# A change to a kernel

A Trainium2 kernel in raw Bass. Each change is traced through the code before it is run; then its result is given, and at the end why.

## The inputs

From the reference program:

~~~python
D_MODEL = 1024
BATCH = 1
SEQ = 256
DEPTH = 2
N_MIXERS = 2
N_EVEN = (DEPTH + 1) // 2
N_ODD = DEPTH // 2
N_MOD = 6
POOL_WINDOWS = (2, 4, 8, 16)
N_POOL_GROUPS = len(POOL_WINDOWS)
POOL_GROUP_DIM = D_MODEL // N_POOL_GROUPS
N_HEADS = 8
HEAD_DIM = D_MODEL // (2 * N_HEADS)
V_HEAD_DIM = 2 * HEAD_DIM
LAMBDA_VEC_INIT_STD = 0.1
N_BUCKETS = 32
MAX_DISTANCE = 128
Q_BLOCK = 128
D_FF = ((8 * D_MODEL // 3 + 255) // 256) * 256
N_EXPERTS = 8
TOP_K = 2
D_FF_EXPERT = 7 * D_MODEL // 2
EPS = 1e-6
kernel_name = "hybrid_pool_diffattn_moe_trunk"
_drawn_inputs = setup_inputs
def setup_inputs(seed: int = 0) -> dict:
    key = jax.random.key(seed)
    ks = jax.random.split(key, 17)
    f32 = jnp.float32
    D = D_MODEL
    nrm = lambda k, shape, fan_in: jax.random.normal(k, shape, f32) * (fan_in ** -0.5)
    return {
        "x": jax.random.normal(ks[0], (BATCH, SEQ, D), f32),
        "c": jax.random.normal(ks[1], (BATCH, D), f32),
        "w_mod": nrm(ks[2], (DEPTH, D, N_MOD * D), D) * 0.5,
        "b_mod": 0.01 * jax.random.normal(ks[3], (DEPTH, N_MOD * D), f32),
        "norm_g": 1.0 + 0.05 * jax.random.normal(ks[4], (DEPTH, 4, D), f32),
        "pool_w": nrm(ks[5], (N_EVEN, N_POOL_GROUPS, POOL_GROUP_DIM, POOL_GROUP_DIM), POOL_GROUP_DIM),
        "pool_scale": 1.0 + 0.1 * jax.random.normal(ks[6], (N_EVEN, D), f32),
        "w_qkv": nrm(ks[7], (N_ODD, D, 3 * D), D),
        "w_o": nrm(ks[8], (N_ODD, D, D), D),
        "subln_g": 1.0 + 0.05 * jax.random.normal(ks[9], (N_ODD, V_HEAD_DIM), f32),
        "lambda_vecs": LAMBDA_VEC_INIT_STD * jax.random.normal(ks[10], (N_ODD, 4, HEAD_DIM), f32),
        "rel_bias": 0.5 * jax.random.normal(ks[11], (N_BUCKETS, N_HEADS), f32),
        "ffn_w_gu": nrm(ks[12], (N_EVEN, D, 2 * D_FF), D),
        "ffn_w_down": nrm(ks[13], (N_EVEN, D_FF, D), D_FF),
        "w_router": nrm(ks[14], (N_ODD, D, N_EXPERTS), D),
        "moe_w_gu": nrm(ks[15], (N_ODD, N_EXPERTS, D, 2 * D_FF_EXPERT), D),
        "moe_w_down": nrm(ks[16], (N_ODD, N_EXPERTS, D_FF_EXPERT, D), D_FF_EXPERT),
    }
def setup_inputs(seed=0):
    import zlib
    import numpy as np
    out = dict(_drawn_inputs(seed))
    spreads = {}
    factors = {}
    for name, (base, spread) in spreads.items():
        noise = np.random.default_rng([zlib.crc32(name.encode()), seed]).standard_normal(out[name].shape)
        drawn = base * np.exp(spread * noise) if base else spread * noise
        out[name] = __import__('jax').numpy.asarray(drawn.astype(out[name].dtype))
    for name, factor in factors.items():
        out[name] = (out[name] * factor).astype(out[name].dtype)
    return out
~~~

## The kernel

This version passes the check below. Parts that the changes do not touch are left out, as marked.

~~~python
import math
from contextlib import ExitStack
import numpy as np
import concourse.bass as bass
from concourse import mybir
from concourse.alu_op_type import AluOpType as ALU
ACT = mybir.ActivationFunctionType
AX_X = mybir.AxisListType.X
F32 = mybir.dt.float32
F32R = mybir.dt.float32r
BF16 = mybir.dt.bfloat16
I32 = mybir.dt.int32
U32 = mybir.dt.uint32
P = 128
D = 1024
S = 256
T = S // P
KC = D // P
# ... lines 19 to 30 left out
RAW = 6
SPL = 3
UNIT = 2048
FC = 256
NCF = FF // FC
# ... lines 36 to 49 stand in the diff
TAIL_MODS = [[(0, 5, 0), (0, 5, 1), (0, 5, 2)], [(0, 5, 3), (1, 3, 0), (1, 3, 1)]]
QKV_MODS = [[(1, 3, 2), (1, 3, 3)], [(1, 4, 0), (1, 4, 1)], [(1, 4, 2), (1, 4, 3)], [(1, 5, 0), (1, 5, 1)],
            [(1, 5, 2), (1, 5, 3)], []]
R_FFN, Q_FFN = len(HEAD), 0
TURN_MODS = sum(len(m) for m in LOOP_MODS)
TURN_UNITS = 3 * LOOP_STEPS + TURN_MODS
assert TURN_UNITS % RAW == 0 and 3 * LOOP_STEPS % SPL == 0
# ... lines 57 to 69 left out
R_GROUP = [R_QKV + 2 * g + sum(len(m) for m in QKV_MODS[:g]) for g in range(6)]
# ... lines 71 to 75 left out
assert EXPERT_UNITS % RAW == 0 and EXPERT_UNITS % MRING == 0
ROW = [[0, 1, 2, 3, 4, 5], [6, 0, 1, 2, 3, 4]]
ROW_ORDER = [[2, 5], [1, 0, 2, 3, 4, 5]]
ROW_BANK = [[None, None, 0, None, None, 2], [2, 0, 0, 2, 0, 6]]
ROW_GAIN = {1: 0, 2: 1, 4: 2, 5: 3}
def gain_loads(i):
# ... lines 82 to 88 stand in the diff
def shape_constants():
    consts = np.zeros((P, 5, P), np.float32)
    consts[:, 0] = np.eye(P)
    consts[:, 1] = 1.0
    consts[:, 2] = np.triu(np.ones((P, P)), 1)
# ... lines 94 to 96 left out
    for g, w in enumerate(WINDOWS):
# ... lines 98 to 114 left out
def build_trunk(nc, x, c, w_mod, b_mod, norm_g, pool_w, pool_scale, w_qkv, w_o, subln_g, lambda_vecs,
# ... lines 116 to 118 left out
    h_dram = nc.dram_tensor("expert_input", (S, D), F32, kind="Internal").ap()
    acc_dram = [nc.dram_tensor(f"expert_sum{i}", (S + P, D), F32, kind="Internal").ap() for i in range(2)]
    with ExitStack() as ctx:
        def sb(name, shape, dt=F32):
            return ctx.enter_context(nc.sbuf_tensor(name, shape, dt))
        def sem(name):
            return ctx.enter_context(nc.semaphore(name))
# ... lines 126 to 128 left out
        raw = sb("raw", [P, RAW, UNIT])
# ... lines 130 to 139 left out
        subln = sb("subln", [P, P])
        zeros = sb("zeros", [P, P], BF16)
        wr = sb("wr", [P, KC, NE])
        silu_c = sb("silu_c", [P, KC])
# ... lines 144 to 146 left out
        lam = sb("lam", [P, 4])
# ... lines 148 to 157 left out
        cols = sb("cols", [P, 8, KC])
        modc = sb("modc", [P, 5, KC])
        ident, ones, before, slots, reverse = (consts[:, i, :] for i in range(5))
# ... lines 161 to 181 left out
        rows = early("rows", [P, 7, D])
        scr = early("scr", [P, 6 * D])
        ysb = early("ysb", [P, T, D])
        gain = early("gain", [P, 2, D])
# ... lines 186 to 188 left out
        sb("row4", [P, D])
        whx1 = sb("whx1", [P, UNIT], F32R)
        whx2 = sb("whx2", [P, UNIT], F32R)
        sb("scr_rest", [P, 4 * D])
# ... lines 193 to 196 left out
        pool_m = scr[:, 0:4 * 384].rearrange("p (g s) -> p g s", g=4)
        poolw = scr[:, 1536:3584].rearrange("p (g c e) -> p g c e", g=4, c=2)
        onehot = scr[0:N_BUCKETS, 3584:3840]
        relb = scr[0:N_BUCKETS, 3840:3848]
        bias_row = scr[0:NH, 3848:3848 + S + P]
        lamv = scr[:, 4352:4608].rearrange("p (v d) -> p v d", v=4)
# ... lines 203 to 210 stand in the diff
        ht32 = scr[:, 0:2048].rearrange("p (k s) -> p k s", k=KC)
        moe_out = scr[:, 2048:4096].rearrange("p (t d) -> p t d", t=T)
        y_e = scr[:, 4096:5120]
        hg = hs[:, 0, :]
        pooled_t = ysb[:, :, :].rearrange("p t (k s) -> p (t k) s", s=S)
        bias_t = ysb[:, :, :].rearrange("p t (k s) -> p (t k) s", s=S)
        att_s = [tmp[:, 768 * b:768 * b + 768].rearrange("p (c k) -> p c k", c=2) for b in range(3)]
        att_at = [gain[:, 0, 384 * b:384 * b + 384] for b in range(2)]
        junk = gain[:, 0, 768:1024].rearrange("p (t e) -> p t e", t=T)
        ps = ctx.enter_context(nc.psum_tensor("ps", [P, 8, 512], F32))
        def bank(b, n=512):
            return ps[:, b, 0:n]
        raw_loaded = [sem(f"raw_loaded{i}") for i in range(RAW)]
        hi_ready = sem("hi_ready")
        unit_done = sem("unit_done")
        unit_used = sem("unit_used")
        x_loaded = sem("x_loaded")
        c_loaded = sem("c_loaded")
        consts_loaded = sem("consts_loaded")
        pool_loaded = [sem(f"pool_loaded{i}") for i in range(2)]
        small_loaded = sem("small_loaded")
        lam_loaded = sem("lam_loaded")
        wr_loaded = sem("wr_loaded")
        scale_loaded = sem("scale_loaded")
        gain_loaded = [sem(f"gain_loaded{i}") for i in range(2)]
        bmod_loaded = [sem(f"bmod_loaded{i}") for i in range(4)]
        first_gain_loaded = sem("first_gain_loaded")
# ... lines 238 to 246 stand in the diff
        m1_ps = sem("m1_ps")
        pooled_done = sem("pooled_done")
        ht_v = sem("ht_v")
        rows_zeroed = sem("rows_zeroed")
        zeros_ready = sem("zeros_ready")
        silu_ready = sem("silu_ready")
        gemv = sem("gemv")
        row_ps = sem("row_ps")
        row_done = sem("row_done")
# ... lines 256 to 279 left out
        lam_prod = sem("lam_prod")
        lam_exp = sem("lam_exp")
# ... lines 282 to 337 left out
        def _(sp):
            def load(r, rounds, halves):
                if 3 <= r < RAW:
                    sp.wait_ge(raw_loaded[r - 3], 32)
                if RAW <= r < R_FFN + 2 and HEAD[r - RAW][0] in ON_PE:
                    sp.wait_ge(pe_used, head_rank(r - RAW))
                elif RAW <= r < R_FFN + 2:
                    sp.wait_ge(unit_done, head_rank(r - RAW))
                elif r >= RAW:
                    sp.wait_ge(unit_done, r - RAW + 1 + rounds * RAW)
                dst = raw[:, r % RAW, :]
                for view, src in halves(dst):
                    sp.dma_start(view, src).then_inc(raw_loaded[r % RAW], 16)
            def mod_unit(l, g, pair):
                def halves(dst):
                    for kk in range(2):
                        yield (dst[:, kk * D:(kk + 1) * D],
                               w_mod[l].rearrange("(p k) f -> p k f", k=KC)[:, pair * 2 + kk, g * D:(g + 1) * D])
                return halves
            def gu_unit(w, width, chunk, kh):
                def halves(dst):
                    v = dst.rearrange("p (k g j) -> p k g j", k=4, g=2)
                    src = w.rearrange("(k p) f -> p k f", p=P)
                    for g in range(2):
                        yield v[:, :, g, :], src[:, kh * 4:kh * 4 + 4, bass.ds(chunk * FC + g * width, FC)]
                return halves
            def down_unit(w, chunk):
                def halves(dst):
                    for j in range(2):
                        yield dst[:, j * D:(j + 1) * D], w[bass.ds((chunk * 2 + j) * P, P), :]
                return halves
            def col_unit(w, col, kh):
                def halves(dst):
                    v = dst.rearrange("p (k j) -> p k j", k=4)
                    src = w.rearrange("(k p) f -> p k f", p=P)
                    for i in range(2):
                        yield v[:, 2 * i:2 * i + 2, :], src[:, kh * 4 + 2 * i:kh * 4 + 2 * i + 2, col:col + 512]
                return halves
# ... lines 376 to 385 stand in the diff
                    sp.dma_start(gain[:, 1, :], norm_g[0, 1, :].partition_broadcast(P)).then_inc(first_gain_loaded, 16)
            w_gu, w_dn = ffn_w_gu[0], ffn_w_down[0]
            load(R_FFN, 0, gu_unit(w_gu, FF, 0, 0))
            load(R_FFN + 1, 0, gu_unit(w_gu, FF, 0, 1))
            def ffn_step(s, r, mods, it=0):
                load(r, it * (TURN_UNITS // RAW), gu_unit(w_gu, FF, it * LOOP_STEPS + s + 1, 0))
                load(r + 1, it * (TURN_UNITS // RAW), gu_unit(w_gu, FF, it * LOOP_STEPS + s + 1, 1))
                for i, (l, g, pair) in enumerate(mods):
                    load(r + 2 + i, it * (TURN_UNITS // RAW), mod_unit(l, g, it * 2 + pair))
                load(r + 2 + len(mods), it * (TURN_UNITS // RAW), down_unit(w_dn, it * LOOP_STEPS + s))
            with sp.Fori(0, LOOP_TURNS) as it:
                for s, r, _, mods, _ in FFN_LOOP:
                    ffn_step(s, r, mods, it)
            for s, r, _, mods, _ in FFN_TAIL:
                ffn_step(s, r, mods)
            load(R_LAST_DOWN, 0, down_unit(w_dn, NCF - 1))
            for g in range(6):
                for kh in range(2):
                    load(R_GROUP[g] + kh, 0, col_unit(w_qkv[0], g * 512, kh))
                for i, mod in enumerate(QKV_MODS[g]):
# ... lines 406 to 409 left out
            def experts(ps_no):
# ... lines 411 to 418 left out
                def expert(e, last):
                    rounds = e * (EXPERT_UNITS // RAW)
# ... lines 421 to 441 left out
            sp.wait_ge(stored, 16 * T)
        @block.gpsimd
        def _(pool):
            pool.dma_start(mcol[0:6 * KC, :], b_mod[0, :].rearrange("(r j) -> r j", j=P)).then_inc(mcol_loaded, 16)
            for i in range(2):
# ... lines 447 to 455 stand in the diff
            pool.memset(zeros[:, :], 0.0).then_inc(zeros_ready, 1)
            pool.wait_ge(rows_zeroed, 1)
            pool.dma_start(rows[0:1, 5, :], b_mod[0:1, 5 * D:6 * D]).then_inc(bmod_loaded[1], 16)
            def next_gain(i, before):
                pool.wait_ge(row_done, done_rank(*before))
                pool.dma_start(gain[:, i % 2, :], norm_g[i // 4, i % 4, :].partition_broadcast(P)).then_inc(gain_loaded[i % 2], 16)
            def inverse_roots(i, col):
                for t in range(T):
                    cc = 4 * i + col + t
                    pool.wait_ge(ss_ready, cc + 1)
                    pool.tensor_scalar(ss[:, cc:cc + 1], ss[:, cc:cc + 1], EPS, None, ALU.add).then_inc(ms_ready, 1)
                    pool.wait_ge(ms_ready, cc + 1)
                    pool.tensor_tensor(rstd[:, cc:cc + 1], ss[:, cc:cc + 1], minus_half[:, 0:1], ALU.pow).then_inc(rstd_ready, 1)
            pool.wait_ge(half_ready, 1)
            inverse_roots(0, 0)
            pool.wait_ge(scale_loaded, 16)
            pool.wait_ge(pool_loaded[1], 16)
# ... lines 473 to 479 stand in the diff
            pool.wait_ge(dist_ready, 2)
            pool.dma_start(bias_dram, bias_row).then_inc(dist_stored, 16)
            next_gain(3, (0, 2))
            inverse_roots(0, 2)
            inverse_roots(1, 0)
            pool.memset(rows[:, 0:3, :], 0.0).then_inc(rows_zeroed, 1)
            pool.memset(rows[:, 6, :], 0.0).then_inc(rows_zeroed, 1)
            pool.wait_ge(rows_zeroed, 3)
            pool.dma_start(rows[0:1, 0:3, :], b_mod[1:2, D:4 * D].rearrange("a (g d) -> a g d", d=D)).then_inc(bmod_loaded[2], 16)
            pool.dma_start(rows[0:1, 6, :], b_mod[1:2, 0:D]).then_inc(bmod_loaded[2], 16)
            pool.wait_ge(col_ps, 3)
            pool.memset(rows[:, 3:5, :], 0.0).then_inc(rows_zeroed, 1)
            pool.wait_ge(rows_zeroed, 4)
            pool.dma_start(rows[0:1, 3:5, :], b_mod[1:2, 4 * D:6 * D].rearrange("a (g d) -> a g d", d=D)).then_inc(bmod_loaded[3], 16)
            next_gain(4, (0, 2))
            pool.wait_ge(dist_stored, 16)
            pool.wait_ge(lam_prod, 2)
# ... lines 497 to 519 left out
            def experts(ps_no):
# ... lines 521 to 525 left out
                def scatter(e):
# ... lines 527 to 530 left out
                    pool.indirect_dma_start(acc_dram[ps_no], bass.IndirectOffsetOnAxis(ap=to_token[:, 0:1], axis=0), y_e, None,
                                            compute_op=ALU.add).then_inc(scattered, 16)
# ... lines 533 to 551 left out
        def _(act):
            def high(r, q, rounds=0, qo=0):
                act.wait_ge(raw_loaded[r % RAW], 32 * (r // RAW + 1) + 32 * rounds)
                if q >= SPL - 1:
                    act.wait_ge(unit_used, max(q - SPL + 1, 1) + qo)
                act.activation(whi[:, q % SPL, :], raw[:, r % RAW, :], ACT.Copy).then_inc(hi_ready, 1)
            def square_x(i):
                for t in range(T):
# ... lines 560 to 563 left out
                    act.activation(ysb[:, t, :], xs[:, t, :], ACT.Square, scale=D ** -0.5,
# ... lines 565 to 569 left out
            def high_transposed(i):
                for b in range(4):
                    act.wait_ge(ht_ps, 4 * (i - 1) + b + 1)
                    act.activation(thi[:, 512 * b:512 * b + 512], bank(b), ACT.Copy).then_inc(ht_hi, 1)
            def square_y(i):
                for t in range(T):
# ... lines 576 to 579 left out
                    act.activation(hs[:, t, :].rearrange("p (h d) -> p h d", h=2), ps[:, 4 + 2 * t:6 + 2 * t, :],
                                   ACT.Square, scale=D ** -0.5, accum_out=ss[:, 4 * i + 2 + t:4 * i + 3 + t]).then_inc(ss_ready, 1)
            def finish_shift(l, g):
                act.wait_ge(row_ps, row_rank(l, g))
                b = ROW_BANK[l][g]
# ... lines 585 to 598 stand in the diff
                for k in (2 * b, 2 * b + 1):
                    act.activation(pooled_t[:, k, :], ps[:, 4 + b, (k % 2) * S:(k % 2) * S + S], ACT.Copy,
                                   scale=modc[:, 0, k:k + 1]).then_inc(pooled_ready, 1)
# ... lines 602 to 609 stand in the diff
                for k in (2 * b, 2 * b + 1):
                    act.activation(hv[:, k * S:k * S + S], ps[:, 4 + b, (k % 2) * S:(k % 2) * S + S], ACT.Identity,
                                   scale=modc[:, 2, k:k + 1], bias=modc[:, 3, k:k + 1]).then_inc(ht_v, 1)
            def high_modulated(b):
# ... lines 614 to 627 stand in the diff
                act.activation(sg.rearrange("p (j s) -> p j s", j=2), ps[:, b:b + 2, 0:FC], ACT.Silu).then_inc(f_sg, 1)
                act.wait_ge(f_act, s + 1 + it * LOOP_STEPS)
                act.activation(ahi[:, :], actf, ACT.Copy).then_inc(f_ahi, 1)
            def ffn_step(s, r, q, mods, it=0):
                rounds, qo = it * (TURN_UNITS // RAW), it * 3 * LOOP_STEPS
# ... lines 633 to 636 left out
            with act.Fori(0, LOOP_TURNS) as it:
                for s, r, q, mods, _ in FFN_LOOP:
                    ffn_step(s, r, q, mods, it)
            for s, r, q, mods, _ in FFN_TAIL:
# ... lines 641 to 650 left out
            for b in range(4):
                act.wait_ge(bias_ps, b + 1)
                act.copy(bias_t[:, 2 * b:2 * b + 2, :], bank(4 + b).rearrange("p (h k) -> p h k", h=2)).then_inc(bias_ready, 1)
            high_transposed(2)
            def qkv_out(g):
# ... lines 656 to 661 left out
                act.copy(dst, src).then_inc(qkv_ready, 1)
# ... lines 663 to 675 left out
            def at_copy(h):
                act.wait_ge(at_ps, h + 1)
                act.copy(att_at[h % 2], bank(4 + h % 2, 384)).then_inc(at_ready, 1)
# ... lines 679 to 701 left out
            for b in range(4):
                act.wait_ge(ot_ps, b + 1)
                act.activation(thi[:, 512 * b:512 * b + 512], bank(b), ACT.Copy).then_inc(ot_hi, 1)
# ... lines 705 to 708 left out
            def expert_high(ps_no, m, e=0):
                r, q = R_MOE + ps_no * NE * EXPERT_UNITS + m, Q_MOE + ps_no * NE * EXPERT_UNITS + m
                act.wait_ge(raw_loaded[r % RAW], 32 * (r // RAW + 1) + 32 * (EXPERT_UNITS // RAW) * e)
# ... lines 712 to 719 left out
                act.activation(m_hi[m % MRING], raw[:, r % RAW, :], ACT.Copy).then_inc(hi_ready, 1)
# ... lines 721 to 723 left out
            for b in range(4):
                act.wait_ge(ht_ps, 4 * 2 + b + 1)
                act.copy(ht32[:, 2 * b:2 * b + 2, :], bank(b).rearrange("p (k s) -> p k s", k=2)).then_inc(ht32_ready, 1)
            act.preload_act_table(ACT.Exp)
            act.wait_ge(top_ready, 1)
            act.activation(w2[:, 0:2], diff, ACT.Exp).then_inc(e2_ready, 1)
# ... lines 730 to 732 left out
            def experts(ps_no):
                q0, j0, n0 = Q_MOE + ps_no * NE * EXPERT_UNITS, ps_no * NE, ps_no * NE * NCE
                b0 = ps_no * (NE - 1)
                def gathered_high(j):
                    for b in range(2):
                        act.wait_ge(g_ps, 2 * j + b + 1)
                        act.activation(thi[:, 512 * b:512 * b + 512], bank(2 + b), ACT.Copy).then_inc(g_hi, 1)
                def act_high(n):
                    act.wait_ge(e_at, n + 1)
                    act.activation(ahi[:, :], bank(6), ACT.Copy).then_inc(e_ahi, 1)
                def silu(c, used):
                    act.wait_ge(unit_used, used)
                    act.activation(sg, bank(2 * (c % 2)), ACT.Silu).then_inc(e_sg, 1)
                def expert(e, first, last):
                    for c in range(NCE):
# ... lines 748 to 756 left out
                        if c == 3 and last:
                            act.wait_ge(selt_ps, ps_no + 1)
                            act.copy(selg_t, bank(7, S)).then_inc(selt_ready, 1)
# ... lines 760 to 790 left out
            for t in range(T):
                act.wait_ge(gated, T * 3 + t + 1)
                act.activation(hs[:, t, :], moe_out[:, t, :], ACT.Square, scale=D ** -0.5,
                               accum_out=ss[:, 14 + t:15 + t]).then_inc(ss_ready, 1)
        @block.vector
        def _(dve):
# ... lines 797 to 801 left out
            def low(r, q, rounds=0, qo=0):
                dve.wait_ge(hi_ready, q + 1 + qo)
                dve.tensor_tensor(wlo[:, q % SPL, :], raw[:, r % RAW, :], whi[:, q % SPL, :].bitcast(F32),
                                  ALU.subtract).then_inc(unit_done, 1)
            def low_from(dst, src, hi_part, sem_out):
                dve.tensor_tensor(dst, src, hi_part.bitcast(F32), ALU.subtract).then_inc(sem_out, 1)
            def gemv_unit(r, l, g, cols, n, rounds=0, ro=0, no=0):
                dve.wait_ge(raw_loaded[r % RAW], 32 * (r // RAW + 1) + 32 * rounds)
                row = rows[:, ROW[l][g], :]
                if n > 0:
                    dve.wait_ge(unit_done, r + ro)
                dve.scalar_tensor_tensor(row, raw[:, r % RAW, 0:D], cols(0), row, ALU.mult, ALU.add).then_inc(gemv, 1)
                dve.wait_ge(gemv, n + 1 + no)
                dve.scalar_tensor_tensor(row, raw[:, r % RAW, D:2 * D], cols(1), row, ALU.mult, ALU.add).then_inc(unit_done, 1)
            def gemv_units(r, mods, n):
                for i, (l, g, pair) in enumerate(mods):
# ... lines 818 to 828 stand in the diff
                    i = 4 * l + ROW_GAIN[g]
# ... lines 830 to 835 stand in the diff
                        dve.tensor_tensor(row, src, gv, ALU.mult).then_inc(row_done, 1)
            def inverse_root(i, col):
                cc = 4 * i + col
                dve.wait_ge(rstd_ready, cc + 1)
                return rstd[:, cc:cc + 1]
            def modulated(i):
                l, g = divmod(i, 2)
                dve.wait_ge(row_done, done_rank(l, 3 * g + 1))
                for t in range(T):
                    dve.wait_ge(x_done, T * (i - 1) + t + 1)
                    dve.tensor_tensor(hs[:, t, :], xs[:, t, :], rows[:, ROW[l][3 * g + 1], :], ALU.mult).then_inc(scaled, 1)
                dve.wait_ge(shift_done, done_rank(l, 3 * g))
                for t in range(T):
                    rs = inverse_root(i, t)
                    dve.wait_ge(scaled, T * (i - 2) + t + 1)
                    dve.scalar_tensor_tensor(hs[:, t, :], hs[:, t, :], rs, rows[:, ROW[l][3 * g], :],
                                             ALU.mult, ALU.add).then_inc(h_ready, 1)
            def gated_y(i, t):
                return ysb[:, t, :] if i else rows[:, (3, 1)[t], :]
            def residual(i):
                l, g = divmod(i, 2)
                gv = rows[:, ROW[l][3 * g + 2], :].rearrange("p (h d) -> p h d", h=2)
                dve.wait_ge(row_done, done_rank(l, 3 * g + 2))
                for t in (1, 0) if i else (0, 1):
                    if i == 0 or t == 0:
                        dve.wait_ge(ss_ready, 4 * i + 3 + t)
                    dve.tensor_tensor(gated_y(i, t).rearrange("p (h d) -> p h d", h=2), ps[:, 4 + 2 * t:6 + 2 * t, :], gv,
                                      ALU.mult).then_inc(gated, 1)
                for t in range(T):
                    rs = inverse_root(i, 2 + t)
                    dve.wait_ge(gated, T * (i + 1))
                    dve.scalar_tensor_tensor(xs[:, t, :], gated_y(i, t), rs, xs[:, t, :], ALU.mult, ALU.add).then_inc(x_done, 1)
            def low_transposed(i):
                for b in range(4):
                    dve.wait_ge(ht_hi, 4 * (i - 1) + b + 1)
                    low_from(tlo[:, 512 * b:512 * b + 512], bank(b), thi[:, 512 * b:512 * b + 512], ht_lo)
            def head_units(g):
                for r, (row_g, pair) in enumerate(HEAD):
                    if row_g != g:
                        continue
                    n = head_rank(r)
                    row = rows[:, ROW[0][g], :]
                    dve.wait_ge(raw_loaded[r % RAW], 32 * (r // RAW + 1))
                    if pair:
                        dve.wait_ge(unit_done, n - 1)
                        dve.scalar_tensor_tensor(row, raw[:, r % RAW, 0:D], silu_c[:, 2 * pair:2 * pair + 1], row,
                                                 ALU.mult, ALU.add).then_inc(gemv, 1)
                    else:
                        dve.tensor_scalar(row, raw[:, r % RAW, 0:D], silu_c[:, 0:1], None, ALU.mult).then_inc(gemv, 1)
# ... lines 885 to 903 stand in the diff
            dve.wait_ge(m1_ps, 1)
            for k in range(KC):
                dve.wait_ge(pooled_ready, k + 1)
# ... lines 907 to 933 stand in the diff
            dve.wait_ge(bmod_loaded[1], 16)
            dve.wait_ge(bmod_loaded[2], 32)
            dve.wait_ge(bmod_loaded[3], 16)
            def ffn_act(s, so=0):
                dve.wait_ge(f_sg, s + 1 + so)
                b = 2 * (s % 2)
                dve.tensor_tensor(actf.rearrange("p (j s) -> p j s", j=2), sg.rearrange("p (j s) -> p j s", j=2),
                                  ps[:, b:b + 2, FC:2 * FC], ALU.mult).then_inc(f_act, 1)
                dve.wait_ge(f_ahi, s + 1 + so)
                low_from(alo[:, :], actf, ahi[:, :], f_alo)
            with dve.Fori(0, LOOP_TURNS) as it:
                rounds = it * (TURN_UNITS // RAW)
                for s, r, q, mods, n in FFN_LOOP:
                    low(r, q, rounds, it * 3 * LOOP_STEPS)
                    low(r + 1, q + 1, rounds, it * 3 * LOOP_STEPS)
                    for i, (l, g, pair) in enumerate(mods):
                        gemv_unit(r + 2 + i, l, g, lambda kk: silu_c[:, bass.ds(it * 4 + 2 * pair + kk, 1)], n + i,
# ... lines 951 to 977 left out
            def row_max(h):
# ... lines 979 to 989 left out
                dve.tensor_scalar(st[:, 0, :], st[:, 0, :], -HD ** -0.5, None, ALU.mult).then_inc(sc_max, 1)
# ... lines 991 to 1007 left out
            def head_eps(half):
                dve.wait_ge(oms_ready, (half + 1) * T * NH // 2)
                o4 = oss[:, half * 4:half * 4 + 4, :].rearrange("p h t -> p (h t)")
                dve.tensor_scalar(o4, o4, EPS, None, ALU.add).then_inc(omse_ready, 1)
# ... lines 1012 to 1044 left out
            def expert_low(ps_no, m, e=0):
                r, q = R_MOE + ps_no * NE * EXPERT_UNITS + m, Q_MOE + ps_no * NE * EXPERT_UNITS + m
                dve.wait_ge(hi_ready, q + 1 + EXPERT_UNITS * e)
                dve.tensor_tensor(m_lo[m % MRING], raw[:, r % RAW, :], m_hi[m % MRING].bitcast(F32),
                                  ALU.subtract).then_inc(unit_done, 1)
# ... lines 1050 to 1067 left out
            dve.tensor_tensor(mask, oh[0], oh[1], ALU.add).then_inc(mask_ready, 1)
# ... lines 1069 to 1081 left out
            def experts(ps_no):
# ... lines 1083 to 1087 left out
                def select_gated(e):
                    for t in range(T):
                        dve.tensor_scalar(selg[:, t, :], slots, posm[:, t, bass.ds(e, 1)], gates[:, t, bass.ds(e, 1)],
                                          ALU.is_equal, ALU.mult).then_inc(selg_ready, 1)
                def plan_slots(e):
# ... lines 1093 to 1095 left out
                    dve.tensor_scalar(from_token[:, :], v, -1.0, 0.0, ALU.add, ALU.max).then_inc(index_ready, 1)
                    dve.tensor_scalar(plan[:, 2:3], v, 0.0, numbers[:, 2:3], ALU.is_equal, ALU.mult).then_inc(planned, 1)
                    dve.tensor_copy(plan[:, 1:2], ps[:, 7, bass.ds(e, 1)]).then_inc(planned, 1)
                    dve.wait_ge(planned, 3 * j + 1)
                    dve.scalar_tensor_tensor(plan[:, 0:1], v, -1.0, plan[:, 2:3], ALU.add, ALU.add).then_inc(planned, 1)
# ... lines 1101 to 1111 left out
                def times_up(c, n, used):
                    dve.wait_ge(e_sg, n + 1)
                    dve.wait_ge(unit_used, used)
                    dve.tensor_tensor(actf, sg, bank(2 * (c % 2) + 1), ALU.mult).then_inc(e_act, 1)
# ... lines 1116 to 1118 left out
                def add_scattered():
                    dve.wait_ge(acc_loaded, 16 * (ps_no + 1))
                    if ps_no:
                        dve.tensor_tensor(moe_out, moe_out, hs[:, :, :], ALU.add).then_inc(acc_added, 1)
                        dve.wait_ge(acc_added, 1)
                    for i, (t, half, b) in enumerate(SCATTER):
                        dve.wait_ge(scat_ps, 4 * ps_no + i + 1)
                        dst = moe_out[:, t, half * 512:half * 512 + 512]
                        dve.tensor_tensor(dst, dst, bank(b), ALU.add).then_inc(scat_done, 1)
# ... lines 1128 to 1160 left out
                if ps_no == 0:
                    finish_rows(1, (5,))
                    dve.wait_ge(row_done, done_rank(1, 5))
# ... lines 1164 to 1176 left out
            with dve.If(over > 0):
                link_less = dve.tensor_scalar(posm[:, :, :], posm[:, :, :], float(-P), None, ALU.add)
# ... lines 1179 to 1181 left out
            gv = rows[:, ROW[1][5], :]
            dve.wait_ge(row_done, done_rank(1, 5))
            for t in range(T):
                dve.tensor_tensor(ysb[:, t, :], moe_out[:, t, :], gv, ALU.mult).then_inc(gated, 1)
            for t in range(T):
                rs = inverse_root(3, 2 + t)
                dve.wait_ge(gated, T * 3 + t + 1)
                dve.scalar_tensor_tensor(xs[:, t, :], ysb[:, t, :], rs, xs[:, t, :], ALU.mult, ALU.add).then_inc(x_done, 1)
        @block.tensor
        def _(pe):
            def row_sum(l, g):
                for h in range(2):
                    mm = pe.matmul(bank(ROW_BANK[l][g] + h), ones, rows[:, ROW[l][g], h * 512:h * 512 + 512], start=True, stop=True)
                mm.then_inc(row_ps, 1)
# ... lines 1196 to 1204 left out
            def three(out, a_hi, a_lo, b_hi, b_lo, start, stop, check):
                pe.matmul(out, a_hi, b_hi, start=start, stop=False, skip_group_check=check)
                pe.matmul(out, a_hi, b_lo, start=False, stop=False, skip_group_check=check)
                return pe.matmul(out, a_lo, b_hi, start=False, stop=stop, skip_group_check=check)
            def zero_bank(b):
# ... lines 1210 to 1242 stand in the diff
            pe.wait_ge(small_loaded, 32)
# ... lines 1244 to 1251 stand in the diff
            for g in range(4):
                b, c0 = 2 + g // 2, (g % 2) * S
                pe.matmul(ps[:, b, c0:c0 + S], ones, pool_m[:, g, 0:S], start=(g % 2 == 0), stop=False, skip_group_check=True)
                mm = pe.matmul(ps[:, b, c0 + P:c0 + S], ones, pool_m[:, g, S:S + P], start=False, stop=True, skip_group_check=True)
            mm.then_inc(m1_ps, 1)
# ... lines 1257 to 1259 left out
            for b in range(4):
                for t in range(T):
                    for k in (2 * b, 2 * b + 1):
                        c0 = (k % 2) * S
                        g = k // 2
                        if t == 0:
                            mm = pe.matmul(ps[:, 4 + b, c0:c0 + S], hs[:, 0, k * P:k * P + P], pool_m[:, g, 0:S],
                                           start=(k % 2 == 0), stop=False, skip_group_check=True)
                        else:
# ... lines 1269 to 1279 stand in the diff
                    pe.wait_ge(pooled_done, 2 * g + 2)
                    for k in range(2):
                        mm = pe.matmul(ps[:, 4 + 2 * t + g // 2, (g % 2) * FC:(g % 2) * FC + FC],
# ... lines 1283 to 1291 stand in the diff
                    for k in (2 * b, 2 * b + 1):
                        c0 = (k % 2) * S + t * P
# ... lines 1294 to 1306 stand in the diff
                    sl = (q + kh) % SPL
                    for kk in range(4):
                        k = 4 * kh + kk
                        if first and k % 2 == 0:
                            pe.wait_ge(ht_lo, k // 2 + 1)
                        for jj in range(2):
                            for g in range(2):
                                c0 = kk * 512 + g * FC + jj * P
                                o = ps[:, 2 * (s % 2) + jj, g * S:g * S + S]
                                mm = three(o, whi[:, sl, c0:c0 + P], wlo[:, sl, c0:c0 + P], thi3[:, k, :], tlo3[:, k, :],
                                           k == 0 and g == 0, k == KC - 1 and g == 1, True)
                    mm.then_inc(unit_used, 1)
            def ffn_down(s, r, q, it=0, last=False):
                pe.wait_ge(f_alo, s + 1 + it * LOOP_STEPS)
                pe.wait_ge(unit_done, r + 1 + it * TURN_UNITS)
                sl = q % SPL
                for jj in range(2):
                    for t in range(T):
                        a = slice(jj * S + t * P, jj * S + t * P + P)
                        for half in range(2):
                            w = slice(jj * D + half * 512, jj * D + half * 512 + 512)
                            mm = three(bank(4 + 2 * t + half), ahi[:, a], alo[:, a], whi[:, sl, w], wlo[:, sl, w],
# ... lines 1329 to 1335 left out
            with pe.Fori(0, LOOP_TURNS) as it:
                for s, r, q, mods, _ in FFN_LOOP:
                    ffn_gate_up(s + 1, r, q, it)
                    ffn_down(s, r + 2 + len(mods), q + 2, it)
            for s, r, q, mods, _ in FFN_TAIL:
# ... lines 1341 to 1345 left out
            pe.wait_ge(row_done, done_rank(0, 5))
# ... lines 1347 to 1355 left out
            def qkv_group(g, between=None):
                if g >= 2:
                    pe.wait_ge(qkv_ready, g - 1)
                for kh in range(2):
# ... lines 1360 to 1362 left out
                    pe.wait_ge(unit_done, r + 1)
# ... lines 1364 to 1390 left out
            def values(h):
# ... lines 1392 to 1394 left out
                b, at, cols = 6 + h % 2, att_at[h % 2], slice(h * P, h * P + P)
                pe.matmul(ps[:, b, 0:P], at[:, 0:P], vs[:, 0, cols], start=True, stop=True)
                pe.matmul(ps[:, b, P:S], at[:, P:2 * P], vs[:, 0, cols], start=True, stop=False)
                pe.matmul(ps[:, b, P:S], at[:, 2 * P:3 * P], vs[:, 1, cols], start=False, stop=True).then_inc(o_ps, 1)
# ... lines 1399 to 1425 left out
            pe.wait_ge(row_done, done_rank(1, 2))
            pe.wait_ge(shift_done, done_rank(1, 3))
            transposes(ot_ps, heads=True)
            for half in range(2):
                for kh in range(2):
                    r, q = R_WO + 2 * half + kh, Q_WO + 2 * half + kh
                    pe.wait_ge(unit_done, r + 1)
# ... lines 1433 to 1456 left out
            pe.matmul(ps[:, 5, 2 * NE:3 * NE], ones, mask[:, 1, :], start=False, stop=True).then_inc(pos_ps, 1)
            def experts(ps_no):
# ... lines 1459 to 1483 left out
                def half_gate_up(c, g, m, e):
                    for kh in range(2):
                        pe.wait_ge(unit_done, r0 + m + 2 * g + kh + 1 + EXPERT_UNITS * e)
# ... lines 1487 to 1497 left out
                def down(c, n, m, e, first):
# ... lines 1499 to 1501 left out
                    for d in range(2):
                        pe.wait_ge(unit_done, r0 + m + d + 1 + EXPERT_UNITS * e)
# ... lines 1504 to 1553 left out
                if ps_no == 0:
                    pe.wait_ge(row_done, done_rank(1, 5))
# ... lines 1556 to 1584 left out
~~~

## The check

Each version is built for the chip and then run in the instruction-level simulator with its race detector on. The run must end, and the outputs must be finite and agree with the reference within bounds. A version can fail by a data race, a semaphore race, a deadlock, NaN or inf, wrong values, a read of memory that it has not written, or a refusal by the build. The simulator fills memory that was never written with NaN and refuses most reads of bytes that still belong to an earlier tile. The race detector takes semaphore waits and drains, with what follows from them, as order. Queue order serves between TensorE's matmuls and transposes, except in the row-tile case below; on another engine it does not order a compute instruction's write after an earlier compute instruction's read, whatever the distance. It also counts as data races, when nothing orders them, two engines on one PSUM bank and 32-partition quadrant, reads included; two matmuls from different row tiles of one tiling mode into one bank and quadrant; and two Pool instructions in which different Q7 cores both read or both write the same 16 partitions, the cores being counted from each operand's start partition. A wait on an engine's compute instruction covers its earlier compute instructions. Most reads of SBUF or PSUM bytes last written under another tensor's name are refused, padding included.

## Change 1, to the kernel above

~~~diff
--- before.py
+++ after.py
@@ -36,14 +36,13 @@
 FCE = 512
 NCE = FE // FCE
 MRING = 6
-HEAD = [(1, 0), (2, 0), (1, 1), (1, 2), (2, 1), (1, 3), (0, 0), (0, 1), (2, 2), (0, 2),
-        (0, 3), (2, 3), (4, 0), (3, 0), (4, 1), (3, 1), (4, 2), (3, 2), (4, 3), (3, 3)]
-ON_PE = (2, 3)
+HEAD = [(1, 0), (1, 1), (1, 2), (1, 3), (0, 0), (0, 1), (0, 2), (0, 3), (2, 0), (2, 1),
+        (2, 2), (2, 3), (4, 0), (3, 0), (4, 1), (3, 1), (4, 2), (3, 2), (3, 3), (4, 3)]
+ON_PE = (3,)
 def head_rank(r):
     return sum((g in ON_PE) == (HEAD[r][0] in ON_PE) for g, _ in HEAD[:r + 1])
 PE_HEAD = sum(g in ON_PE for g, _ in HEAD)
 DVE_HEAD = len(HEAD) - PE_HEAD
-GATE_USED = max(head_rank(r) for r, (g, _) in enumerate(HEAD) if g == 2)
 LOOP_STEPS = 4
 LOOP_MODS = [[(1, 0, 0), (1, 1, 0)], [(1, 2, 0)], [(1, 0, 1), (1, 1, 1)], [(1, 2, 1)]]
 LOOP_TURNS = (NCF - 1) // LOOP_STEPS
@@ -82,7 +81,7 @@
     return 16 * (i // 2 if i % 2 else i // 2 - 1)
 SCATTER = ((0, 0, 0), (0, 1, 1), (1, 0, 7), (1, 1, 6))
 def row_rank(l, g):
-    return sum(len(order) for order in ROW_ORDER[:l]) + ROW_ORDER[l].index(g)
+    return sum(len(order) for order in ROW_ORDER[:l]) + ROW_ORDER[l].index(g) + 1
 def done_rank(l, g):
     return sum((b % 3 == 0) == (g % 3 == 0)
                for a in range(l + 1) for b in ROW_ORDER[a] if row_rank(a, b) <= row_rank(l, g))
@@ -203,8 +202,6 @@
         lamj = scr[:, 4608:4672]
         bias_rev = scr[:, 4096:6144].rearrange("p (h k) -> p h k", h=NH)
         mcol = scr[0:8 * KC, 4672:4672 + P]
-        shift_row = scr[0:1, 4800:4800 + D]
-        silu_b = gain[:, 0, :].rearrange("p (k m) -> p k m", k=KC)
         hv = tmp[:, 0:UNIT]
         qk_t = scr[:, 0:4096].rearrange("p (m s) -> p m s", m=2 * NH)
         vs = scr[:, 4096:6144].rearrange("p (t e) -> p t e", t=T)
@@ -238,9 +235,7 @@
         mcol_loaded = sem("mcol_loaded")
         cols_ps = sem("cols_ps")
         cols_ready = sem("cols_ready")
-        silu_spread = sem("silu_spread")
         pe_used = sem("pe_used")
-        shift_copied = sem("shift_copied")
         col_ps = sem("col_ps")
         col_step = sem("col_step")
         col_ready = sem("col_ready")
@@ -376,10 +371,10 @@
             sp.dma_start(silu_c[:, :], c.rearrange("a (p k) -> (a p) k", k=KC)).then_inc(c_loaded, 16)
             for r, (g, pair) in enumerate(HEAD):
                 load(r, 0, mod_unit(0, g, pair))
-                if r == 5:
+                if r == 3:
                     sp.dma_start(xs[:, :, :], x[0].rearrange("(t p) d -> p t d", p=P)).then_inc(x_loaded, 16)
                     sp.dma_start(pool_m, pool_in.rearrange("p (g s) -> p g s", g=4)).then_inc(pool_loaded[0], 16)
-                if r == 9:
+                if r == 7:
                     sp.dma_start(poolw, pool_w[0].rearrange("g (c p) e -> p g c e", p=P)).then_inc(pool_loaded[1], 16)
                     sp.dma_start(rows[:, 6, :], pool_scale[0, :].partition_broadcast(P)).then_inc(scale_loaded, 16)
                 if r == 11:
@@ -447,9 +442,10 @@
                 pool.dma_start(mcol[(6 + i) * KC:(7 + i) * KC, :],
                                norm_g[0, 2 * i, :].rearrange("(r j) -> r j", j=P)).then_inc(mcol_loaded, 16)
             pool.dma_start(consts[:, :, :], consts_in[:, 0:5 * P].rearrange("p (i s) -> p i s", i=5)).then_inc(consts_loaded, 16)
-            pool.dma_start(rows[0:1, 2, :], b_mod[0:1, 2 * D:3 * D]).then_inc(bmod_loaded[0], 16)
+            pool.dma_start(rows[0:1, 3, :], b_mod[0:1, 2 * D:3 * D]).then_inc(bmod_loaded[0], 16)
             pool.dma_start(relb, rel_bias).then_inc(small_loaded, 16)
             pool.dma_start(onehot, onehot_in).then_inc(small_loaded, 16)
+            pool.dma_start(lamv, lambda_vecs[0].partition_broadcast(P)).then_inc(lam_loaded, 16)
             pool.memset(bias_row[:, S:S + P], NEG).then_inc(dist_ready, 1)
             pool.memset(minus_half[:, :], -0.5).then_inc(half_ready, 1)
             pool.memset(rows[:, 5, :], 0.0).then_inc(rows_zeroed, 1)
@@ -473,7 +469,6 @@
             for ch in range(2):
                 pool.tensor_tensor(poolw[:, :, ch, :], poolw[:, :, ch, :], rows[:, 6, :].rearrange("p (g e) -> p g e", g=4),
                                    ALU.mult).then_inc(scale_folded, 1)
-            pool.dma_start(lamv, lambda_vecs[0].partition_broadcast(P)).then_inc(lam_loaded, 16)
             pool.dma_start(subln[:, :], subln_g[0, :].partition_broadcast(P)).then_inc(lam_loaded, 16)
             pool.dma_start(wr[:, :, :], w_router[0].rearrange("(k p) e -> p k e", p=P)).then_inc(wr_loaded, 16)
             pool.dma_start(numbers[:, 0:3], consts_in[:, 5 * P:5 * P + 3]).then_inc(wr_loaded, 16)
@@ -585,14 +580,15 @@
                 act.copy(rows[:, ROW[l][g], :].rearrange("p (h d) -> p h d", h=2), ps[:, b:b + 2, :]).then_inc(shift_done, 1)
             act.wait_ge(c_loaded, 16)
             act.activation(silu_c[:, :], silu_c[:, :], ACT.Silu).then_inc(silu_ready, 1)
-            act.wait_ge(silu_ready, 1)
-            act.copy(silu_b, silu_c[:, :].unsqueeze(2).to_broadcast([P, KC, P])).then_inc(silu_spread, 1)
             act.wait_ge(cols_ps, 1)
             act.copy(cols[:, :, :], ps[:, 6, 0:8 * KC].rearrange("p (i k) -> p i k", k=KC)).then_inc(cols_ready, 1)
             act.wait_ge(dist_ps, 1)
             act.activation(bias_row[:, 0:S], ps[0:NH, 5, 0:S], ACT.Copy, scale=HD ** 0.5).then_inc(dist_ready, 1)
             square_x(0)
             normalize(0)
+            act.wait_ge(lam_prod, 2)
+            act.activation(lam[:, 2:4], lam[:, 0:2], ACT.Exp).then_inc(lam_exp, 1)
+            act.preload_act_table(ACT.Silu)
             act.wait_ge(col_ready, 1)
             for b in range(4):
                 act.wait_ge(pooled_ps, b + 1)
@@ -602,8 +598,6 @@
             square_y(0)
             square_x(1)
             normalize(1)
-            act.wait_ge(pe_used, PE_HEAD)
-            act.copy(shift_row.rearrange("p (h d) -> p h d", h=2), ps[0:1, 2:4, :]).then_inc(shift_copied, 1)
             high(R_FFN, 0)
             def modulate(b):
                 act.wait_ge(ht_ps, b + 1)
@@ -614,14 +608,10 @@
                 act.wait_ge(ht_v, 2 * b + 2)
                 act.activation(thi[:, 512 * b:512 * b + 512], hv[:, 512 * b:512 * b + 512], ACT.Copy).then_inc(ht_hi, 1)
             act.wait_ge(unit_done, R_FFN)
-            modulate(0)
-            for b in range(1, 4):
+            for b in range(4):
                 modulate(b)
-                high_modulated(b - 1)
-            high_modulated(3)
+                high_modulated(b)
             high(R_FFN + 1, 1)
-            act.wait_ge(lam_prod, 2)
-            act.activation(lam[:, 2:4], lam[:, 0:2], ACT.Exp).then_inc(lam_exp, 1)
             def ffn_act(s, it=0):
                 act.wait_ge(unit_used, 3 * s + 2 + it * 3 * LOOP_STEPS)
                 b = 2 * (s % 2)
@@ -818,11 +808,7 @@
                     gemv_unit(r + i, l, g, lambda kk: silu_c[:, 2 * pair + kk:2 * pair + kk + 1], n + i)
             def finish_rows(l, groups):
                 for g in groups:
-                    if (l, g) == (0, 2):
-                        dve.wait_ge(pe_used, GATE_USED)
-                        dve.wait_ge(first_gain_loaded, 16)
-                    else:
-                        dve.wait_ge(row_ps, row_rank(l, g))
+                    dve.wait_ge(row_ps, row_rank(l, g))
                     b = ROW_BANK[l][g]
                     src = ps[:, b:b + 2, :]
                     row = rows[:, ROW[l][g], :].rearrange("p (h d) -> p h d", h=2)
@@ -830,6 +816,8 @@
                     gv = gain[:, i % 2, :].rearrange("p (h d) -> p h d", h=2)
                     if i > 1:
                         dve.wait_ge(gain_loaded[i % 2], gain_loads(i))
+                    else:
+                        dve.wait_ge(first_gain_loaded, 16)
                     if g % 3 == 1:
                         dve.scalar_tensor_tensor(row, src, 1.0, gv, ALU.add, ALU.mult).then_inc(row_done, 1)
                     else:
@@ -885,19 +873,22 @@
                     dve.wait_ge(gemv, n)
                     dve.scalar_tensor_tensor(row, raw[:, r % RAW, D:2 * D], silu_c[:, 2 * pair + 1:2 * pair + 2], row,
                                              ALU.mult, ALU.add).then_inc(unit_done, 1)
-                    yield r
             def scale_columns(i, n, src):
                 dve.wait_ge(col_ps, n)
                 dve.scalar_tensor_tensor(modc[:, 4, :], src, 1.0, cols[:, 3 * i + 1, :], ALU.add, ALU.add).then_inc(col_step, 1)
                 dve.wait_ge(col_step, i + 1)
                 return dve.tensor_tensor(modc[:, 2 * i, :], modc[:, 4, :], cols[:, 6 + i, :], ALU.mult)
             dve.wait_ge(silu_ready, 1)
-            for _ in head_units(1):
-                pass
+            head_units(1)
             dve.wait_ge(cols_ready, 1)
             scale_columns(0, 1, ps[:, 7, 0:KC]).then_inc(col_ready, 1)
-            for _ in head_units(0):
-                pass
+            dve.wait_ge(lam_loaded, 16)
+            for i in range(2):
+                if i:
+                    dve.wait_ge(lam_prod, 1)
+                dve.tensor_tensor_reduce(lamj, lamv[:, 2 * i, :], lamv[:, 2 * i + 1, :], 1.0, 0.0,
+                                         ALU.mult, ALU.add, lam[:, i:i + 1]).then_inc(lam_prod, 1)
+            head_units(0)
             dve.wait_ge(col_ps, 2)
             dve.tensor_tensor(modc[:, 1, :], ps[:, 7, KC:2 * KC], cols[:, 0, :], ALU.add).then_inc(col_ready, 1)
             dve.wait_ge(col_ready, 2)
@@ -907,27 +898,20 @@
                 g = k // 2
                 dve.scalar_tensor_tensor(pooled_t[:, k, :], ps[:, 2 + g // 2, (g % 2) * S:(g % 2) * S + S], modc[:, 1, k:k + 1],
                                          pooled_t[:, k, :], ALU.mult, ALU.add).then_inc(pooled_done, 1)
+            head_units(2)
             finish_rows(0, (2,))
-            units = head_units(4)
-            next(units)
             residual(0)
-            for _ in units:
-                pass
-            scale_columns(1, 3, ps[:, 0, 0:KC])
-            dve.wait_ge(col_ps, 4)
-            dve.tensor_tensor(modc[:, 3, :], ps[:, 1, 0:KC], cols[:, 3, :], ALU.add).then_inc(unit_done, PE_HEAD)
+            head_units(4)
+            dve.wait_ge(pe_used, PE_HEAD)
+            dve.tensor_tensor(modc[:, 3, :], ps[:, 2, 0:KC], cols[:, 3, :], ALU.add)
+            scale_columns(1, 3, ps[:, 3, 0:KC]).then_inc(unit_done, PE_HEAD)
             low(R_FFN, 0)
             for b in range(4):
                 dve.wait_ge(ht_hi, b + 1)
                 low_from(tlo[:, 512 * b:512 * b + 512], hv[:, 512 * b:512 * b + 512], thi[:, 512 * b:512 * b + 512], ht_lo)
             low(R_FFN + 1, 1)
+            dve.wait_ge(lam_exp, 1)
             dve.wait_ge(lam_loaded, 32)
-            for i in range(2):
-                if i:
-                    dve.wait_ge(lam_prod, 1)
-                dve.tensor_tensor_reduce(lamj, lamv[:, 2 * i, :], lamv[:, 2 * i + 1, :], 1.0, 0.0,
-                                         ALU.mult, ALU.add, lam[:, i:i + 1]).then_inc(lam_prod, 1)
-            dve.wait_ge(lam_exp, 1)
             link(dve.tensor_tensor(lam[:, 0:1], lam[:, 3:4], lam[:, 2:3], ALU.subtract))
             link(dve.tensor_scalar(lam[:, 0:1], lam[:, 0:1], -LAMBDA_INIT, None, ALU.add))
             link(dve.tensor_scalar(subln[:, :], subln[:, :], 1.0 - LAMBDA_INIT, None, ALU.mult))
@@ -1210,33 +1194,20 @@
                 for h in range(4):
                     pe.matmul(ps[:, b, h * P:h * P + P], zeros[:, :], zeros[:, :], start=(h == 0), stop=False,
                               skip_group_check=True)
-            gate_units = [r for r, (g, _) in enumerate(HEAD) if g == 2]
             shift_units = [r for r, (g, _) in enumerate(HEAD) if g == 3]
-            def gate_unit(r):
-                pe.wait_ge(raw_loaded[r % RAW], 32 * (r // RAW + 1))
-                pair = HEAD[r][1]
-                for kk in range(2):
-                    for h in range(2):
-                        mm = pe.matmul(bank(ROW_BANK[0][2] + h), silu_b[:, 2 * pair + kk, :],
-                                       raw[:, r % RAW, kk * D + h * 512:kk * D + h * 512 + 512],
-                                       start=(pair == 0 and kk == 0), stop=(pair == 3 and kk == 1))
-                mm.then_inc(pe_used, 1)
             def shift_unit(r):
                 pe.wait_ge(raw_loaded[r % RAW], 32 * (r // RAW + 1))
                 pair = HEAD[r][1]
                 for kk in range(2):
-                    k = 2 * pair + kk
-                    for h in range(2):
-                        mm = pe.matmul(ps[0:1, 2 + h, :], silu_c[:, k:k + 1],
-                                       raw[:, r % RAW, kk * D + h * 512:kk * D + h * 512 + 512],
-                                       start=(k == 0), stop=(k == KC - 1))
+                    for k in range(KC):
+                        mm = pe.matmul(ps[:, 2, k:k + 1], raw[:, r % RAW, kk * D + k * P:kk * D + k * P + P],
+                                       silu_c[:, 2 * pair + kk:2 * pair + kk + 1], start=(pair == 0 and kk == 0 and k == 0),
+                                       stop=(pair == 3 and kk == 1), skip_group_check=True)
                 mm.then_inc(pe_used, 1)
             def column_sums(g, out):
                 for k in range(KC):
                     mm = pe.matmul(out[:, k:k + 1], rows[:, ROW[0][g], k * P:k * P + P], ones[:, 0:1], start=True, stop=True)
                 mm.then_inc(col_ps, 1)
-            pe.wait_ge(silu_spread, 1)
-            gate_unit(gate_units[0])
             pe.wait_ge(consts_loaded, 16)
             pe.wait_ge(mcol_loaded, 48)
             pe.transpose(ps[:, 6, 0:8 * KC], mcol, ident[0:8 * KC, 0:8 * KC]).then_inc(cols_ps, 1)
@@ -1244,8 +1215,7 @@
             pe.matmul(ps[0:NH, 5, 0:S], relb, onehot, start=True, stop=True).then_inc(dist_ps, 1)
             pe.wait_ge(bmod_loaded[0], 16)
             for h in range(2):
-                pe.matmul(bank(ROW_BANK[0][2] + h), ones[0:1, :], rows[0:1, 2, h * 512:h * 512 + 512], start=False, stop=False)
-            gate_unit(gate_units[1])
+                pe.matmul(bank(ROW_BANK[0][2] + h), ones[0:1, :], rows[0:1, 3, h * 512:h * 512 + 512], start=True, stop=False)
             pe.wait_ge(unit_done, 4)
             column_sums(1, ps[:, 7, 0:KC])
             pe.wait_ge(pool_loaded[0], 16)
@@ -1269,11 +1239,9 @@
                             mm = pe.matmul(ps[:, 4 + b, c0 + P:c0 + S], hs[:, 1, k * P:k * P + P], pool_m[:, g, S:S + P],
                                            start=False, stop=True, skip_group_check=True)
                 mm.then_inc(pooled_ps, 1)
-            gate_unit(gate_units[2])
             pe.wait_ge(unit_done, 8)
             pe.wait_ge(pooled_ready, KC)
             column_sums(0, ps[:, 7, KC:2 * KC])
-            gate_unit(gate_units[3])
             pe.wait_ge(scale_folded, 2)
             for t in range(T):
                 for g in range(4):
@@ -1283,9 +1251,12 @@
                                        pooled_t[:, 2 * g + k, t * P:t * P + P], poolw[:, g, k, :],
                                        start=(g % 2 == 0 and k == 0), stop=(k == 1), skip_group_check=True)
                 mm.then_inc(mix_ps, 1)
+            pe.wait_ge(unit_done, 12)
+            for h in range(2):
+                mm = pe.matmul(bank(ROW_BANK[0][2] + h), ones, rows[:, 2, h * 512:h * 512 + 512], start=False, stop=True)
+            mm.then_inc(row_ps, 1)
             for r in shift_units[:-1]:
                 shift_unit(r)
-            shift_unit(shift_units[-1])
             for t in range(T):
                 pe.wait_ge(h_ready, T + t + 1)
                 for b in range(4):
@@ -1294,13 +1265,9 @@
                         mm = pe.transpose(ps[:, 4 + b, c0:c0 + P], hs[:, t, k * P:k * P + P], ident)
                     if t:
                         mm.then_inc(ht_ps, 1)
+            shift_unit(shift_units[-1])
             pe.wait_ge(unit_done, DVE_HEAD)
-            pe.wait_ge(row_done, done_rank(0, 2))
-            column_sums(4, ps[:, 0, 0:KC])
-            pe.wait_ge(shift_copied, 1)
-            for k in range(KC):
-                mm = pe.matmul(ps[:, 1, k:k + 1], shift_row[:, k * P:k * P + P], ones[0:1, 0:1], start=True, stop=True)
-            mm.then_inc(col_ps, 1)
+            column_sums(4, ps[:, 3, 0:KC])
             def ffn_gate_up(s, r, q, it=0, first=False):
                 for kh in range(2):
                     pe.wait_ge(unit_done, r + kh + 1 + it * TURN_UNITS)
~~~

### Trace

**Step 1. Inventory, in diff order.**
- Constants: `HEAD` is reordered, `ON_PE` becomes `(3,)`, `GATE_USED` goes.
- `row_rank` gains `+ 1`.
- The views `shift_row` and `silu_b` go, with the semaphores `silu_spread` and `shift_copied`.
- SP: x and `pool_m` load at `r == 3`, `poolw` and the scale row at `r == 7`.
- Pool: the gate bias goes to `rows[0:1, 3, :]`; the `lamv` DMA moves to the early block, still on `lam_loaded`; `subln` stays late.
- ACT: `silu_b` and `shift_row` copies go; Exp moves forward with a Silu preload; the modulate loop is regrouped.
- DVE: the gate is summed in `rows[:, 2, :]`; lambda products move before `head_units(0)` behind `lam_loaded` at 16; column work reads banks 2 and 3.
- PE: gate units go; the bias opens banks 0 and 1; shift units give columns in bank 2; `column_sums(4)` goes to bank 3.

**Step 2. Ranks and loads.** PE units are r = 13, 15, 17, 18, so `PE_HEAD` is 4 and `DVE_HEAD` is 16. DVE order is g = 1, 0, 2, 4, matching the non-PE order of `HEAD`, so `dve.wait_ge(gemv, n)` counts correctly. Load 6 waits for `unit_done` 1, load 17 for `unit_done` 12, load 18 for 13, load 19 for `pe_used` 1, load 21 for `pe_used` 2. Could the last shift unit block load 18? It follows transposes that need the residual; load 18 needs unit (4,0), which DVE does right after the residual. No cycle. `unit_done` ends at 16 + 4 = 20, which ACT waits for as `R_FFN`.

**Step 3. `row_rank`.** PE now runs `mm.then_inc(row_ps, 1)` for the gate, so row (0,2) is rank 1 and (0,5) rank 2. `done_rank` only compares ranks, so the offset cancels.

**Step 4. Gate sum in banks 0 and 1.** The bias matmul has `start=True`, K = 1, all 128 output partitions, and sets the bits. The later `ones` by `rows[:, 2, ...]` has `start=False` and adds. Does anything open bank 0 or 1 between? Pool sums use 2 and 3, pooling and mixing 4 to 7, distances 5, columns 6 and 7. Nothing printed does. DVE reads after `row_ps` 1, and gate-up writes these banks only after `unit_done` 21.

**Step 5. Row 3 holds the bias and later `gated_y(0, 0)`.** The bias read on PE precedes the `row_ps` increment that DVE awaits before the residual, and a wait on an engine's compute instruction covers its earlier compute instructions. Row 2 is overwritten by `finish_rows` after the same wait. Pool's memset of rows 0 to 2 follows `inverse_roots(1, 0)`, hence ACT's squares of the new x, hence the residual. Rows 3 and 4 are cleared after `col_ps` 3, the increment on `column_sums(4)`.

**Step 6. Shift columns in bank 2.** Only the first of the 64 matmuls has `start`; it clears the bank's bits. Columns k = 1 to 7 find clear bits and overwrite, then all accumulate over four units. PSUM behaves so per the Trainium skill's PSUM page. The operands are [128,128] stationary and [128,1] moving. The bank's earlier pool sums were read before `pooled_done` 8, which the mix waits for. DVE reads bank 2 after `pe_used` 4, while PE may write bank 3: different banks, no collision. The removed `silu_spread` wait is replaced for `silu_c` by `unit_done`, since DVE starts after `silu_ready`.

**Step 7. Columns and ACT.** `modc[:, 3, :]` carries no increment, but the next DVE instruction's increment of `unit_done` covers it. `modc[:, 4, :]` is reused after `dve.wait_ge(col_ready, 2)`, which covers its earlier reader. Exp sits after `normalize(0)`; `lam_prod` comes from DVE without needing ACT's later work, so ACT does not hang. The removed `pe_used` wait before `high(R_FFN, 0)` guarded `shift_row`'s source; where `whi` lies is in left-out lines.

**Step 8. `lamv` bytes.** `lamv` takes columns 4352 to 4607 of `scr`, `lamj` 4608 to 4671, `mcol` 4672 to 4799, and `bias_row` ends at 4231. The early DMA overlaps none of them.

**Step 9. `lam_loaded` at 16.** Two DMAs increment it by 16: `lamv`, early, and `subln`, after the scale fold. The removed DVE code waited for 32 before reading either. The new one says `dve.wait_ge(lam_loaded, 16)` and reads `lamv`. Can `subln`'s increments meet that wait? They are ordered with it only if Pool issues `subln` after `lamv` has landed or after DVE has passed the wait.

Pool's waits before `subln`: `rows_zeroed` 1 (its own memset), `half_ready`, `ss_ready` 1 and 2 through `inverse_roots(0, 0)`, `scale_loaded` 16, `pool_loaded[1]` 16. `ss_ready` comes from ACT's `square_x(0)`, before ACT's `lam_prod` wait. `poolw` and the scale row follow `load(7)`, which needs `unit_done` 2, from `head_units(1)`, ahead of DVE's `lam_loaded` wait. None follows from `lamv`'s completion.

Does the shared Pool queue order them? The Trainium skill's DMA page says completion is not in order, that a semaphore shared by two DMAs in flight can reach a threshold through the later one's engine increments, and that each in-flight slot needs its own semaphore. So a mix of both increments can make 16 with part of `lamv` still missing.

**Step 10. Does any other line close it?** Between `scale_columns(0, ...)` and the products, DVE waits only for `cols_ready`, `col_ps` 1 and `col_step`. `col_ps` 1 needs `consts_loaded`, `mcol_loaded`, `small_loaded`, `bmod_loaded[0]` and `unit_done` 4; none tells of `lamv`. The later `dve.wait_ge(lam_loaded, 32)` guards only `subln`. Elsewhere the printed waits take the full count (`mcol_loaded` 48, `small_loaded` 32) or separate semaphores (`pool_loaded`, `bmod_loaded`).

**Step 11. Weighing.** Banks, rows, ranks and load throttling hold on the printed lines. The fault is the partial wait in step 9. Timing will probably land `lamv` long before `subln` is issued, so values would be right and no hang follows. The order is still missing from the semaphore graph: the increment by `subln` is not ordered with the wait for 16. The forecast is a semaphore race on `lam_loaded`; an unordered read of `lamv` is the same fault seen as data.

Verdict before the run: it fails with a semaphore race (chance of passing: 10 in 100).

### Result

The version failed with a semaphore race.

~~~text
SemaphoreRace: Pool (I-1967) increments semaphore 115:lam_loaded from 16 to 32 and is not ordered after DVE (I-3960)'s wait for it >= 16, which can be met by Pool (I-1947) (incremented it to 16) and also by this update: on hardware the wait may pass after either.
~~~

## Trying a fix

Step 9 found this fault. Pool (I-1947) is the `lamv` DMA that brings `lam_loaded` to 16, Pool (I-1967) the `subln` DMA that takes it from 16 to 32, and DVE (I-3960) the wait for 16. A Pool wait between the two DMAs supplies the missing order.

~~~diff
--- before.py
+++ after.py
@@ -470,4 +470,5 @@
                 pool.tensor_tensor(poolw[:, :, ch, :], poolw[:, :, ch, :], rows[:, 6, :].rearrange("p (g e) -> p g e", g=4),
                                    ALU.mult).then_inc(scale_folded, 1)
+            pool.wait_ge(lam_loaded, 16)
             pool.dma_start(subln[:, :], subln_g[0, :].partition_broadcast(P)).then_inc(lam_loaded, 16)
             pool.dma_start(wr[:, :, :], w_router[0].rearrange("(k p) e -> p k e", p=P)).then_inc(wr_loaded, 16)
~~~

Pool issues `subln` only once all 16 increments of `lamv` have arrived, so the later increment is ordered after those that DVE's wait counts. The totals 16 and 32 stay as they are, and the early `lamv` load and products remain. No deadlock should follow, because the `lamv` DMA waits for nothing that comes after it. The main risk is a second fault in the gate or shift rework that this race hid, perhaps resting on left-out lines. Chance of passing: 82 in 100.

The patched version passed the check.

The run confirms that a Pool wait for 16 before the `subln` DMA removes the race; the patched version was not run on a chip. The patch cures the fault and keeps the early `lamv` load and lambda products. It gives up Pool's freedom to issue `subln` and what follows while `lamv` is in flight. A semaphore for `subln` alone, with the later wait for 32 changed to 16 on it, is another place to mend.

## Why change 1 failed

The deciding rule is in the message and the Trainium skill's DMA page, which reports stale reads on trn2 when two DMAs in flight share a semaphore, because engines add their increments separately. A chip could therefore read a partial `lamv`; how likely that is was not measured. Before the change `dve.wait_ge(lam_loaded, 32)` stood ahead of the first read, so the full count covered both loads.

The trace in hindsight. Step 9 decided it, and step 10 found no other line to close it. Step 7 is false in one place: "the next DVE instruction's increment of `unit_done` covers it". The next instruction, the first in `scale_columns`, increments `col_step`; `unit_done` comes from the second, `dve.tensor_tensor(modc[:, 2 * i, :], ...)`, which still covers the write. Step 9's list of Pool waits leaves out `ms_ready`, which Pool raises itself, so its conclusion stands. The last sentence of step 10 is too broad: the printed waits on `raw_loaded` take a running count of 32 a round, neither the full count nor one semaphore per load, and the next load into a slot is held back by `unit_done` or `pe_used`. Step 7 left `whi`'s place to unprinted lines, and step 11's timing was a guess. The patched version passed without touching the banks, rows, ranks and early Exp of steps 2 to 8, which settles those doubts for the check.

To carry over. When a change splits one wait for the full count of several DMAs into an earlier partial wait, check that no other DMA on that semaphore can increment it before the wait is passed or the counted increments have arrived; otherwise the partial count does not say which load landed.
